# A change to a kernel

A Trainium2 kernel in Tile. Each change is traced through the code before it is run; then its result is given, and at the end why.

## The inputs

From the reference program:

~~~python
D_MODEL = 1024
BATCH = 1
SEQ = 256
DEPTH = 2
GRID_W = 64
CTX_LEN = 256
HEAD_DIM = D_MODEL // 16
FNET_GROUPS = 4
FNET_GROUP_DIM = D_MODEL // 8
FNET_WIDTH = FNET_GROUPS * FNET_GROUP_DIM
RET_HEADS = 4
RET_QK_DIM = HEAD_DIM
RET_V_DIM = 2 * HEAD_DIM
RET_CHUNK = 128
EVEN_SPLITS = (FNET_WIDTH,
               FNET_WIDTH + RET_HEADS * RET_QK_DIM,
               FNET_WIDTH + 2 * RET_HEADS * RET_QK_DIM,
               FNET_WIDTH + 2 * RET_HEADS * RET_QK_DIM + RET_HEADS * RET_V_DIM)
EVEN_IN_WIDTH = FNET_WIDTH + 2 * RET_HEADS * RET_QK_DIM + 2 * RET_HEADS * RET_V_DIM
EVEN_OUT_WIDTH = FNET_WIDTH + RET_HEADS * RET_V_DIM
DIFF_HEADS = 8
DIFF_V_DIM = 2 * HEAD_DIM
ODD_IN_WIDTH = 3 * DIFF_HEADS * 2 * HEAD_DIM
ODD_OUT_WIDTH = DIFF_HEADS * DIFF_V_DIM
Q_BLOCK = 128
ROPE_BASE = 10000.0
FFN_DIM = 256 * ((8 * D_MODEL // 3 + 255) // 256)
N_EXPERTS = 8
TOP_K = 2
EXPERT_DIM = 7 * D_MODEL // 2
N_MOD = 6
EPS = 1e-6
~~~

The reference program's inputs, by name, type and shape:

~~~text
x: float32 [1, 256, 1024]
c: float32 [1, 1024]
ctx: float32 [1, 256, 1024]
c_ctx: float32 [1024]
w_mod: float32 [2, 1024, 6144]
b_mod: float32 [2, 6144]
w_in_even: float32 [1, 1024, 2048]
w_out_even: float32 [1, 1024, 1024]
ret_decay_fwd: float32 [1, 4]
ret_decay_bwd: float32 [1, 4]
ffn_w1: float32 [1, 1024, 2816]
ffn_w3: float32 [1, 1024, 2816]
ffn_w2: float32 [1, 2816, 1024]
w_in_odd: float32 [1, 1024, 3072]
w_out_odd: float32 [1, 1024, 1024]
q_norm_gain: float32 [1, 64]
k_norm_gain: float32 [1, 64]
lambda_q1: float32 [1, 64]
lambda_k1: float32 [1, 64]
lambda_q2: float32 [1, 64]
lambda_k2: float32 [1, 64]
subln_gain: float32 [1, 128]
w_router: float32 [1, 1024, 8]
moe_w1: float32 [1, 8, 1024, 3584]
moe_w3: float32 [1, 8, 1024, 3584]
moe_w2: float32 [1, 8, 3584, 1024]
~~~

## The kernel

This version passes the check below. Parts that the changes do not touch are left out, as marked.

~~~python
import math
from collections import deque
from contextlib import ExitStack
import numpy as np
import concourse.bacc as bacc
import concourse.bass as bass
import concourse.tile as tile
from concourse import mybir
from concourse.bass_utils import run_bass_kernel_spmd
F32 = mybir.dt.float32
F32R = mybir.dt.float32r
U32 = mybir.dt.uint32
I32 = mybir.dt.int32
AF = mybir.ActivationFunctionType
ALU = mybir.AluOpType
AX = mybir.AxisListType
P = 128
D = 1024
KT = D // P
NC = 256
T = 512
FFN = 2816
NFT = FFN // P
EXP = 8
EDIM = 3584
NF = EDIM // 512
EPS = 1e-6
RAW, RAW0, RAWF, RAW2, RAW3, WS, WS2 = 4, 5, 6, 5, 2, 3, 1
LAM_INIT = 0.8 - 0.6 * float(np.exp(-0.3))
S_DEC, S_QG, S_QGS, S_KG, S_KGS, S_SUB, S_LAM, S_BMOD, S_C, S_WR = np.cumsum(
    [0, 8, 64, 64, 64, 64, 1, 4, 96, 16])
S_END = int(S_WR) + 64
C_ID, C_RC, C_RS, C_R, C_IO, C_TRI, C_END = np.cumsum([0, 128, 128, 128, 128, 128, 128])
def program(ctx, tc, a, out, upto=99, tap=None):
    nc = tc.nc
    V, S, G, TE = nc.vector, nc.scalar, nc.gpsimd, nc.tensor
    if tap is None:
        def tap(*_):
            pass
    def pool(name, bufs=1, **kw):
        return tc.tile_pool(name=name, bufs=bufs, **kw)
    ps = ctx.enter_context(pool("ps", 8, space=bass.MemoryType.PSUM))
    keep = ctx.enter_context(pool("keep"))
    rawp = ctx.enter_context(pool("raw", RAW))
    wsp = ctx.enter_context(pool("ws", WS))
    tmp = ctx.enter_context(pool("tmp", side="right"))
    early = ctx.enter_context(ExitStack())
    xs = [early.enter_context(pool("xc", side="right")).tile([P, KT, NC], F32, name="xc"),
          keep.tile([P, KT, NC], F32, name="xl")]
    def bank(name="ps"):
        return ps.tile([P, 512], F32, tag="ps", name=name)
    def t512(name):
        return tmp.tile([P, 512], F32, tag="t", name=name, bufs=6)
    def split(hi, lo, full, eng=None):
        S.copy(hi, full)
        (eng or V).tensor_tensor(lo, full, hi.bitcast(F32), op=ALU.subtract)
    def mm3(o, wh, wl, xh, xl, first, last, **kw):
        TE.matmul(o, wh, xh, start=first, stop=False, **kw)
        TE.matmul(o, wh, xl, start=False, stop=False, **kw)
        TE.matmul(o, wl, xh, start=False, stop=last, **kw)
    small = keep.tile([P, S_END], F32, name="small")
    nc.sync.dma_start(small, a["small"])
    const = keep.tile([P, C_END], F32, name="const")
    nc.scalar.dma_start(const, a["const"])
    for i in range(2):
        nc.scalar.dma_start(xs[i].rearrange("p k t -> p (k t)"), a["x"][i])
    ident = const[:, C_ID:C_ID + P]
    ones = keep.tile([P, P], F32, name="ones")
    V.memset(ones, 1.0)
    ring, pairs = [], [wsp] * WS
    def buffers(*pools):
        ring[:] = [p for p, n in pools for _ in range(n)]
    def load(src):
        p = ring.pop(0)
        ring.append(p)
        t = p.tile([P, 2048], F32, tag="raw", name="raw")
        nc.sync.dma_start(t, src)
        return t
    class Stream:
        def __init__(self, ahead):
            self.todo, self.ready, self.split_, self.ahead, self.eng = deque(), deque(), deque(), ahead, V
        def add(self, *srcs):
            self.todo.extend(srcs)
        def _more(self):
            t = load(self.todo.popleft())
            self.ready.extend((t, q) for q in range(2))
        def fetch(self, n=None):
            for _ in range(n or not self.ready):
                self._more()
        def prepare(self, n):
            while len(self.split_) < n and (self.ready or self.todo):
                self.fetch()
                t, q = self.ready.popleft()
                p = pairs.pop(0)
                pairs.append(p)
                hi = p.tile([P, 1024], F32R, tag="whi", name="whi")
                lo = p.tile([P, 1024], F32R, tag="wlo", name="wlo")
                split(hi, lo, t[:, 1024 * q:1024 * (q + 1)], self.eng)
                self.split_.append((hi, lo))
        def take(self, ahead=None):
            self.prepare(1 + (self.ahead if ahead is None else ahead))
            return self.split_.popleft()
    W = Stream(1)
    seq = [(e, f) for e in range(EXP) for f in range(NF)]
    def plan_experts():
        for i, at in enumerate(seq + [None]):
            srcs = [a[n][at] for n in ("moe_w1", "moe_w3") if at]
            if i:
                srcs.append(a["moe_w2"][seq[i - 1]])
            W.add(*(b[:, 2048 * h:2048 * (h + 1)] for b in srcs for h in range(2)))
    silu_c = keep.tile([P, KT, 32], F32, name="silu_c")
    V.memset(silu_c, 0.0)
    S.activation(silu_c[:, :, 0:2], small[:, S_C:S_C + 16].rearrange("p (k s) -> p k s", s=2), AF.Silu)
    mods = [keep.tile([P, 48, 2], F32, name=f"mods{l}") for l in range(2)]
    def adaln(l, chunks):
        last = None
        def done(c, row):
            pt = bank("pt")
            for b in range(4):
                TE.transpose(pt[:, P * b:P * (b + 1)], row[:, P * b:P * (b + 1)], ident)
            red = tmp.tile([P, 4, 2], F32, tag="red", name="red", bufs=2)
            V.tensor_reduce(red, pt.rearrange("p (b j s) -> p b s j", b=4, j=4)[:, :, 0:2, :],
                            axis=AX.X, op=ALU.add)
            m = mods[l][:, 4 * c:4 * c + 4, :]
            bm = small[:, S_BMOD + 48 * l + 4 * c:S_BMOD + 48 * l + 4 * c + 4]
            V.tensor_tensor(m, red, bm.unsqueeze(2).to_broadcast([P, 4, 2]), op=ALU.add)
            if c // 2 in (1, 4):
                V.tensor_scalar_add(m, m, 1.0)
        for c in chunks:
            pm = bank("pm")
            for half in range(2):
                w = load(a["w_mod"][l, c, half]).rearrange("p (k n) -> p k n", n=512)
                for j in range(4):
                    TE.matmul(pm[32 * j:32 * j + 32, :], silu_c[:, 4 * half + j, :], w[:, j, :],
                              start=half == 0, stop=half == 1)
                if half == 0:
                    if last:
                        done(*last)
                    yield
            row = t512("row")
            S.copy(row, pm)
            last = c, row
            yield
        done(*last)
        yield
    def run(steps, n=None):
        while n is None or n > 0:
            try:
                next(steps)
            except StopIteration:
                return
            if n is not None:
                n -= 1
    def mod(l, m, kt, s):
        return mods[l][:, 8 * m + kt, s:s + 1]
    def new_acc():
        return tmp.tile([P, T], F32, tag="acc", name="acc", bufs=1)
    def add_square(acc, kt, s, eng=V):
        c = slice(NC * s, NC * (s + 1))
        if kt == 0:
            S.activation(acc[:, c], xs[s][:, kt], AF.Square)
        else:
            sq = t512("sq")[:, :NC]
            S.activation(sq, xs[s][:, kt], AF.Square)
            eng.tensor_tensor(acc[:, c], acc[:, c], sq, op=ALU.add)
    def rsqrt(r, w, scale):
        h = tmp.tile([P, 8], F32, tag="rh", name="rh", bufs=2)[:, :w]
        g = tmp.tile([P, 8], F32, tag="rg", name="rg", bufs=2)[:, :w]
        V.tensor_scalar(h, r, scale, EPS, op0=ALU.mult, op1=ALU.add)
        yield
        V.tensor_scalar(r.bitcast(I32), h.bitcast(I32), -0.5, 1597463007.0, op0=ALU.mult, op1=ALU.add)
        yield
        for _ in range(3):
            V.tensor_mul(g, r, r)
            yield
            V.scalar_tensor_tensor(g, g, -0.5, h, op0=ALU.mult, op1=ALU.mult)
            yield
            V.scalar_tensor_tensor(r, g, 1.5, r, op0=ALU.add, op1=ALU.mult)
            yield
    class Rstd:
        def __init__(self, src, n, cols):
            self.m, self.n = cols // P, n
            self.pt = bank("pt")
            for i in range(self.m):
                TE.transpose(self.pt[:, P * i:P * (i + 1)], src[:, P * i:P * (i + 1)], ident)
        def root(self):
            m = self.m
            r = tmp.tile([P, 4], F32, tag="r4", name="r4", bufs=2)[:, :m]
            V.tensor_reduce(r, self.pt[:, :P * m].rearrange("p (m q) -> p m q", q=P), axis=AX.X, op=ALU.add)
            yield
            yield from rsqrt(r, m, 1.0 / self.n)
            self.r = r
        def chain(self):
            yield from self.root()
            m, r = self.m, self.r
            self.dg = t512("dg").rearrange("p (m q) -> p m q", q=P)[:, :m]
            V.tensor_tensor(self.dg, ident.unsqueeze(1).to_broadcast([P, m, P]),
                            r.unsqueeze(2).to_broadcast([P, m, P]), op=ALU.mult)
            yield
        def get(self):
            pr = bank("pr")[:, :P * self.m]
            TE.matmul(pr, ones, self.dg.rearrange("p m q -> p (m q)"), start=True, stop=True)
            return pr
    def rstd_of(src, n, cols):
        r = Rstd(src, n, cols)
        run(r.chain())
        yield
        yield r.get()
    def modulated(l, m, rstd, kts, kinds, hhi, hlo):
        for kt in kts:
            t = t512("nt")
            cs = [slice(NC * i, NC * (i + 1)) for i in range(len(kinds))]
            for c, s in zip(cs, kinds):
                V.scalar_tensor_tensor(t[:, c], xs[s][:, kt], mod(l, m + 1, kt, s), rstd[:, c],
                                       op0=ALU.mult, op1=ALU.mult)
                yield
            for c, s in zip(cs, kinds):
                shift = mod(l, m, kt, s)
                if kt % 2:
                    S.activation(t[:, c], t[:, c], AF.Identity, bias=shift)
                    S.copy(hhi[:, kt, c], t[:, c])
                    G.tensor_tensor(hlo[:, kt, c], t[:, c], hhi[:, kt, c].bitcast(F32), op=ALU.subtract)
                else:
                    S.activation(hhi[:, kt, c], t[:, c], AF.Identity, bias=shift)
                    V.scalar_tensor_tensor(hlo[:, kt, c], t[:, c], shift, hhi[:, kt, c].bitcast(F32),
                                           op0=ALU.add, op1=ALU.subtract)
                yield
    def together(a, b):
        for _ in a:
            next(b, None)
        run(b)
    def normed_by(acc, n, cols, filler, n1, n2):
        run(filler, n1)
        steps = rstd_of(acc, n, cols)
        next(steps)
        run(filler, n2)
        return next(steps)
    def half_norms(l, m, acc):
        steps = rstd_of(acc[:, :NC], D, NC)
        next(steps)
        hhi, hlo = yield
        rstd = next(steps)
        lat = Rstd(acc[:, NC:], D, NC)
        together(modulated(l, m, rstd, range(KT), (0,), hhi[:, :, :NC], hlo[:, :, :NC]), lat.chain())
        yield
        run(modulated(l, m, lat.get(), range(KT), (1,), hhi[:, :, NC:], hlo[:, :, NC:]))
        yield
    def residual(l, m, dt, po, acc, kinds=(0, 1), eng=V):
        for i, s in enumerate(kinds):
            V.scalar_tensor_tensor(xs[s][:, dt], po[:, NC * i:NC * (i + 1)], mod(l, m, dt, s), xs[s][:, dt],
                                   op0=ALU.mult, op1=ALU.add)
            if acc is not None:
                add_square(acc, dt, s, eng)
    def token_major(hhi, hlo, banks):
        banks.extend(bank("ptm") for _ in range(4))
        for q in range(4):
            wh, wl = W.take()
            for k2 in range(2):
                kt = 2 * q + k2
                c = slice(512 * k2, 512 * (k2 + 1))
                for tt, po in enumerate(banks):
                    tk = slice(P * tt, P * (tt + 1))
                    TE.matmul(po, hhi[:, kt, tk], wh[:, c], start=kt == 0, stop=False)
                    TE.matmul(po, hhi[:, kt, tk], wl[:, c], start=False, stop=False)
                    TE.matmul(po, hlo[:, kt, tk], wh[:, c], start=False, stop=kt == KT - 1)
                yield
    def transposed(po, w, hh, hl, off=0):
        wh, wl = w
        for kt in range(KT):
            c = slice(off + P * kt, off + P * (kt + 1))
            mm3(po, wh[:, c], wl[:, c], hh(kt), hl(kt), kt == 0, kt == KT - 1)
    W.add(*(a["w_in_even"][c, h] for c in (0, 1, 2) for h in range(2)))
    W.add(*(a["w_gate_even"][h] for h in range(2)))
    W.add(*(a["w_out_even"][h] for h in range(4)))
    raw0_st = ExitStack()
    raw0 = raw0_st.enter_context(pool("raw0", RAW0, reuse_waits="tile"))
    buffers((raw0, RAW0), (rawp, RAW))
    acc = new_acc()
    for s in range(2):
        for kt in range(KT):
            add_square(acc, kt, s)
    first = adaln(0, (0, 2))
    run(first, 3)
    steps = rstd_of(acc, D, T)
    next(steps)
    run(first)
    rstd = next(steps)
    W.fetch()
    second = adaln(0, (1, 3))
    ad0 = adaln(0, range(4, 12))
    act = early.enter_context(pool("act", side="right"))
    hhi = act.tile([P, KT, T], F32R, tag="hhi", name="hhi")
    hlo = act.tile([P, KT, T], F32R, tag="hlo", name="hlo")
    run(modulated(0, 0, rstd, range(4), (0, 1), hhi, hlo))
    fb, qb, vb = [], [], []
    fsteps = token_major(hhi, hlo, fb)
    run(fsteps, 2)
    run(second, 2)
    run(fsteps, 1)
    run(second)
    buffers((rawp, RAW))
    run(modulated(0, 0, rstd, range(4, 8), (0, 1), hhi, hlo))
    tap("h0_hi", hhi.bitcast(F32))
    tap("h0_lo", hlo.bitcast(F32))
    run(fsteps)
    raw0_st.close()
    with ExitStack() as st:
        mix = st.enter_context(pool("mix"))
        qz = {n: mix.tile([P, 4, T], F32R, name=f"qz{n}") for n in "hl"}
        for n in "hl":
            G.memset(qz[n].bitcast(F32), 0.0)
        kT = {n: mix.tile([P, 2, T], F32R, name=f"kT{n}") for n in "hl"}
        yf = mix.tile([P, 4, T], F32, name="yf")
        fch = mix.tile([P, 1280], F32R, tag="ath", name="fch")
        fcl = mix.tile([P, 1280], F32R, tag="atl", name="fcl")
        uh = mix.tile([P, 4, 512], F32R, tag="tok", name="uh", bufs=2)
        ul = mix.tile([P, 4, 512], F32R, tag="tok", name="ul", bufs=2)
        fc = load(a["four"])
        split(fch, fcl, fc[:, :1280])
        for tt, po in enumerate(fb):
# ... lines 321 to 323 left out
        def four_a(gr):
            ah = mix.tile([P, 2, T], F32R, tag="fah", name="fah")
            al = mix.tile([P, 2, T], F32R, tag="fal", name="fal")
            for s in range(2):
                pa = bank("pa")
                for t2 in range(2):
                    d = slice(P * gr, P * (gr + 1))
                    n = slice(512 * t2, 512 * (t2 + 1))
                    mm3(pa, uh[:, 2 * s + t2, d], ul[:, 2 * s + t2, d], fch[:, n], fcl[:, n], t2 == 0, t2 == 1)
                pv = pa.rearrange("p (c n) -> p c n", c=2)
                split(ah[:, :, NC * s:NC * (s + 1)], al[:, :, NC * s:NC * (s + 1)], pv)
            return ah, al
        def four_b(gr, ah, al):
            py = bank("py")
            for c in range(2):
                m = slice(1024 + P * c, 1024 + P * (c + 1))
                mm3(py, fch[:, m], fcl[:, m], ah[:, c], al[:, c], c == 0, c == 1)
            S.copy(yf[:, gr], py)
        qsteps = token_major(hhi, hlo, qb)
        run(qsteps, 2)
        run(ad0, 1)
        for gr in range(4):
            ab = four_a(gr)
            if gr < 3:
                run(qsteps, 2)
            run(ad0, 1 if gr < 3 else 2)
            four_b(gr, *ab)
        run(qsteps)
        tap("y0", yf)
        dec = small[:, S_DEC:S_DEC + 8]
        lg = mix.tile([P, 8], F32, name="lg")
        u = mix.tile([P, 8], F32, name="u")
        v2 = mix.tile([P, 8], F32, name="v2")
        w2 = mix.tile([P, 8], F32, name="w2")
        V.tensor_scalar_mul(u, dec, -1.0)
        V.tensor_tensor(u, u, dec, op=ALU.min)
# ... lines 360 to 371 left out
        masks = mix.tile([P, 4, 6, P], F32, name="masks")
        R = const[:, C_R:C_R + P]
        dist = mix.tile([P, 8, P], F32, tag="ath", name="dist")
# ... lines 375 to 380 left out
        for h in range(4):
            lf, lb = lg[:, h:h + 1], lg[:, 4 + h:5 + h]
            ex = mix.tile([P, 7, P], F32, tag="fah", name="ex")
# ... lines 384 to 399 left out
        tok = mix.tile([P, 4, 512], F32, tag="tok", name="qk", bufs=2)
        for tt, po in enumerate(qb):
            r = tok[:, tt]
            if tt < 2:
                S.copy(r, po)
                continue
            pv = po.rearrange("p (h d) -> p h d", d=64)
            rv = r.rearrange("p (h d) -> p h d", d=64)
            t = t512("rt")
            tv = t.rearrange("p (h d) -> p h d", d=64)
            V.tensor_tensor(rv, pv, rc[:, tt - 2].unsqueeze(1).to_broadcast([P, 8, 64]), op=ALU.mult)
            for hf in range(2):
                d, o = slice(32 * hf, 32 * hf + 32), slice(32 - 32 * hf, 64 - 32 * hf)
                V.tensor_tensor(tv[:, :, d], pv[:, :, o],
                                rs[:, tt - 2, d].unsqueeze(1).to_broadcast([P, 8, 32]), op=ALU.mult)
            G.tensor_add(r, r, t)
        def pair(i, pr):
            pt = bank("pt")
            c = slice(256 * i + P * pr, 256 * i + P * (pr + 1))
            for tt in range(4):
                TE.transpose(pt[:, P * tt:P * (tt + 1)], tok[:, tt, c], ident)
            if i == 1:
                S.mul(kT["h"][:, pr], pt, 0.125)
                V.scalar_tensor_tensor(kT["l"][:, pr], pt, 0.125, kT["h"][:, pr].bitcast(F32),
                                       op0=ALU.mult, op1=ALU.subtract)
            else:
                for j in range(2):
                    rows = slice(64 * j, 64 * j + 64)
                    split(qz["h"][rows, 2 * pr + j], qz["l"][rows, 2 * pr + j], pt[rows])
        vsteps = token_major(hhi, hlo, vb)
        run(vsteps, 2)
        run(ad0, 1)
        run(vsteps, 2)
        pair(0, 0)
        pair(1, 0)
        run(vsteps, 2)
        run(ad0, 1)
        pair(0, 1)
        pair(1, 1)
        run(vsteps)
        vh = mix.tile([P, 4, 512], F32R, tag="tok", name="vh", bufs=2)
        vl = mix.tile([P, 4, 512], F32R, tag="tok", name="vl", bufs=2)
        for tt, po in enumerate(vb):
            split(vh[:, tt], vl[:, tt], po)
        if upto <= 2:
            return
        oms = [mix.tile([P, 2, T], F32, tag=f"fa{n}", name=f"om{n}") for n in "hl"]
        spans = []
        for j in range(4):
            off = spans[-1][0].stop if spans else 0
            spans.append((slice(off, off + (T if j < 2 else NC)), 0 if j < 2 else NC))
        def scores(h):
            ah = mix.tile([P, 1536], F32R, tag="ath", name="ah")
            al = mix.tile([P, 1536], F32R, tag="atl", name="al")
            for j, (c, i0) in enumerate(spans):
# ... lines 455 to 461 left out
                if j % 2 == 0:
                    V.tensor_mul(t, pS, mk[:, P:P + n])
                else:
                    V.tensor_mul(t[:, :NC], pS[:, :NC], mk[:, :NC])
                    if n > NC:
# ... lines 467 to 470 left out
        def gate(h):
            pg = bank("pg")
            transposed(pg, W.take(), lambda k: hhi[:, k], lambda k: hlo[:, k])
            sg = t512("sg")
            S.activation(sg, pg, AF.Silu)
            return sg
        def mixed(h, ah, al, sg):
# ... lines 478 to 484 left out
            V.tensor_mul(om, po, sg)
            yield
            steps = rstd_of(sq, P, T)
            next(steps)
            yield
            V.tensor_mul(om, om, next(steps))
            yield
        last = iter(())
        for h in range(4):
            st_ = scores(h)
            run(last, 1)
            sg = gate(h)
            new = mixed(h, *st_, sg)
            run(new, 1)
            run(last)
            last = new
        mh = act.tile([P, KT, T], F32R, tag="hhi", name="mh")
        ml = act.tile([P, KT, T], F32R, tag="hlo", name="ml")
        for kt in range(4):
            split(mh[:, kt], ml[:, kt], yf[:, kt])
        run(ad0, 2)
        run(last, 1)
        run(ad0, 2)
        run(last)
        for kt in range(4, KT):
            split(mh[:, kt], ml[:, kt], oms[kt // 2 - 2][:, kt % 2])
# ... lines 511 to 514 left out
    sf = ctx.enter_context(ExitStack())
    rawf = sf.enter_context(pool("rawf", RAWF, reuse_waits="tile"))
    buffers((rawf, RAWF), (rawp, RAW))
    for g in range(2):
        W.add(a["ffn_13"][g])
# ... lines 520 to 531 left out
    for s in range(2):
        tk = slice(NC * s, NC * (s + 1))
        for i, w in enumerate(ws):
            po = bank("po")[:, :NC]
            transposed(po, w, lambda k: mh[:, k, tk], lambda k: ml[:, k, tk])
            residual(0, 2, KT - 2 + i, po, acc, (s,))
            if s == 1 and i == 0:
                norms = half_norms(0, 3, acc)
                run(norms, 1)
    tap("x0a0", xs[0])
    tap("x0a1", xs[1])
    if upto <= 4:
        return
    ad1 = adaln(1, range(0, 12))
    hhi = act.tile([P, KT, T], F32R, tag="hhi", name="hhi")
    hlo = act.tile([P, KT, T], F32R, tag="hlo", name="hlo")
    run(ad0)
    norms.send((hhi, hlo))
    acc = new_acc()
    fp = sf.enter_context(pool("ffn", 3))
    gg = []
    def ffn_hidden(ft):
        if ft >= NFT:
            return
        if ft % 2 == 0:
            gg.append(tuple(fp.tile([P, 2, T], F32R, tag=f"g{n}", name=f"g{n}") for n in "hl"))
        gh, gl = gg[-1]
        p1, p3 = bank("p1"), bank("p3")
        if ft == 0:
            ws = [W.take() for _ in range(2)]
            for s in range(2):
                tk = slice(NC * s, NC * (s + 1))
                for kt in range(KT):
                    for po, (wh, wl) in zip((p1, p3), ws):
                        c = slice(P * kt, P * (kt + 1))
                        mm3(po[:, tk], wh[:, c], wl[:, c], hhi[:, kt, tk], hlo[:, kt, tk], kt == 0, kt == KT - 1)
                run(norms, 1)
        else:
            for po in (p1, p3):
                transposed(po, W.take(), lambda k: hhi[:, k], lambda k: hlo[:, k])
        sl = t512("sl")
        S.activation(sl, p1, AF.Silu)
        V.tensor_mul(sl, sl, p3)
        split(gh[:, ft % 2], gl[:, ft % 2], sl)
    ffn_hidden(0)
    ffn_hidden(1)
    NG = NFT // 2
    for g in range(NG):
        ffn_hidden(2 * g + 2)
        gh, gl = gg[g]
        if g == NG - 3:
            buffers((rawp, RAW))
        if g == NG - 1:
            ws = [W.take() for _ in range(2)]
            for s in range(2):
                tk = slice(NC * s, NC * (s + 1))
                for dt in range(KT):
# ... lines 589 to 593 left out
                    residual(0, 5, dt, po, acc, (s,))
                    if s == 1 and dt == 3:
                        norms = half_norms(1, 0, acc)
                        run(norms, 1)
            break
        for dt in range(KT):
            if dt % 4 == 0:
                wh, wl = W.take()
            po = bank("po")
            for k in range(2):
                c = slice(256 * (dt % 4) + P * k, 256 * (dt % 4) + P * (k + 1))
                mm3(po, wh[:, c], wl[:, c], gh[:, k], gl[:, k], k == 0, k == 1)
            residual(0, 5, dt, po, None)
        if g > 0:
            run(ad1, 1)
        ffn_hidden(2 * g + 3)
    tap("x0b0", xs[0])
    tap("x0b1", xs[1])
    if upto <= 5:
        return
    sf.close()
    for g in range(4):
        W.add(*(a["w_in_odd"][i, g] for i in ((0, 1, 2) if g else (1, 0, 2))))
    W.add(*(a["w_out_odd"][g] for g in range(4)))
    hhi = act.tile([P, KT, T], F32R, tag="hhi", name="hhi")
    hlo = act.tile([P, KT, T], F32R, tag="hlo", name="hlo")
    run(ad1, 3)
    norms.send((hhi, hlo))
    with ExitStack() as st:
        at = st.enter_context(pool("att"))
        lp = at.tile([P, 2], F32, name="lp")
        for i in range(2):
            V.tensor_mul(lp[:, i:i + 1], small[:, S_LAM + 2 * i:S_LAM + 2 * i + 1],
                         small[:, S_LAM + 2 * i + 1:S_LAM + 2 * i + 2])
        pl = bank("pl")
        TE.matmul(pl[:, 0:2], ones, lp, start=True, stop=True)
        le = at.tile([P, 2], F32, name="le")
        S.activation(le, pl[:, 0:2], AF.Exp)
        lam = at.tile([P, 1], F32, name="lam")
# ... lines 633 to 635 left out
        sub = at.tile([P, 1], F32, name="sub")
        V.tensor_scalar_mul(sub, small[:, S_SUB:S_SUB + 1], 1.0 - LAM_INIT)
        tabs = {}
        for nm, o in (("q", S_QG), ("k", S_KG)):
            t = at.tile([P, 2, 2, 64], F32, name=f"tab_{nm}")
            for i, (cc, g0) in enumerate(((C_RC, o), (C_RS, o + 64))):
                V.tensor_tensor(t[:, i], const[:, cc:cc + P].rearrange("p (t d) -> p t d", t=2),
                                small[:, g0:g0 + 64].unsqueeze(1).to_broadcast([P, 2, 64]), op=ALU.mult)
            tabs[nm] = t
        qzs = [{n: at.tile([P, 2, 2, NC], F32R, name=f"qz{n}{i}") for n in "hl"} for i in range(2)]
# ... lines 646 to 648 left out
        oh = at.tile([P, KT, NC], F32R, name="oh")
        ol = at.tile([P, KT, NC], F32R, name="ol")
        def proj_halves(done):
            ws = [W.take() for _ in range(2)]
            for half in range(2):
                pb = bank("pp")
                for kt in range(KT):
                    wh, wl = ws[kt // 4]
                    c = slice(256 * (kt % 4), 256 * (kt % 4 + 1))
                    for i in range(2):
                        po = pb[:, 256 * i:256 * (i + 1)]
                        tk = slice(NC * half + P * i, NC * half + P * (i + 1))
                        kw = dict(skip_group_check=True)
                        TE.matmul(po, hhi[:, kt, tk], wh[:, c], start=kt == 0 and i == 0, stop=False, **kw)
                        TE.matmul(po, hhi[:, kt, tk], wl[:, c], start=False, stop=False, **kw)
                        TE.matmul(po, hlo[:, kt, tk], wh[:, c], start=False, stop=kt == KT - 1 and i == 1, **kw)
                if half == 0:
                    first = pb
                    yield
            done(0, first)
            done(1, pb)
            yield
        def proj(tiles, done):
            banks = [bank("pp") for _ in range(len(tiles) // 2)]
            for q in range(2):
                wh, wl = W.take()
                for k4 in range(4):
                    kt = 4 * q + k4
                    c = slice(256 * k4, 256 * (k4 + 1))
                    for i, tt in enumerate(tiles):
                        po = banks[i // 2][:, 256 * (i % 2):256 * (i % 2 + 1)]
                        tk = slice(P * tt, P * (tt + 1))
                        f, e = kt == 0 and i % 2 == 0, kt == KT - 1 and i % 2 == 1
                        kw = dict(skip_group_check=True)
                        TE.matmul(po, hhi[:, kt, tk], wh[:, c], start=f, stop=False, **kw)
                        TE.matmul(po, hhi[:, kt, tk], wl[:, c], start=False, stop=False, **kw)
                        TE.matmul(po, hlo[:, kt, tk], wh[:, c], start=False, stop=e, **kw)
                    if kt % 2:
                        yield
            for i, po in enumerate(banks):
                done(tiles[2 * i] // 2, po)
        def normed(nm, half, po):
            sq = t512("sq")
            S.activation(sq, po, AF.Square)
            ss = tmp.tile([P, 8], F32, tag="ss", name="ss", bufs=2)
# ... lines 694 to 715 left out
        def heads(r):
            pt = bank("pt")
            for h in range(2):
                for i in range(2):
                    TE.transpose(pt[:, P * (2 * h + i):P * (2 * h + i + 1)],
                                 r[:, 256 * i + P * h:256 * i + P * (h + 1)], ident)
            return pt.rearrange("p (h t) -> p h t", h=2)
        class Group:
            def __init__(self, g):
                self.kT = {n: at.tile([P, 2, T], F32R, tag=f"kT{n}", name=f"kT{n}", bufs=2) for n in "hl"}
                self.v = {n: at.tile([P, 4, 256], F32R, tag=f"v{n}", name=f"v{n}", bufs=2) for n in "hl"}
                self.qz = qzs[g % 2]
                self.r = {}
                self.q = proj(range(2, 4), lambda half, po: self.norm("q", half, po))
                norm_k = lambda half, po: self.norm("k", half, po)
                self.k = proj(range(4), norm_k) if g else proj_halves(norm_k)
                self.vs = proj(range(4), self.values)
            def norm(self, nm, half, po):
                self.r[nm, half] = normed(nm, half, po)
            def values(self, half, po):
                pv = po.rearrange("p (t c) -> p t c", t=2)
                split(self.v["h"][:, 2 * half:2 * half + 2], self.v["l"][:, 2 * half:2 * half + 2], pv)
            def keys(self, half):
                pt = heads(self.r["k", half])
                tk = slice(NC * half, NC * (half + 1))
                split(self.kT["h"][:, :, tk], self.kT["l"][:, :, tk], pt)
            def queries(self):
                pt = heads(self.r["q", 1])
                for m in range(2):
                    rows = slice(64 * m, 64 * m + 64)
                    hi = self.qz["h"][rows, :, m]
                    S.mul(hi, pt[rows], 0.125)
                    V.scalar_tensor_tensor(self.qz["l"][rows, :, m], pt[rows], 0.125, hi.bitcast(F32),
                                           op0=ALU.mult, op1=ALU.subtract)
        class Attend:
            def __init__(self, g, grp):
                self.g, self.grp, self.probs = g, grp, {}
                self.aT = [None, None]
                self.po = None
            def scores(self, h, qt):
                es, rs_ = [], []
                qz, kT = self.grp.qz, self.grp.kT
                for m in range(2):
# ... lines 759 to 761 left out
                    mx = tmp.tile([P, 1], F32, tag="mx", name="mx", bufs=4)
                    V.tensor_reduce(mx, pS, axis=AX.X, op=ALU.max, negate=True)
                    ex = t512("ex")
                    sm = tmp.tile([P, 1], F32, tag="sm", name="sm", bufs=4)
# ... lines 766 to 773 left out
            def turn(self, h, qt):
                if qt == 0:
                    self.aT[h] = {n: at.tile([P, 4, NC], F32R, tag=f"aT{n}", name=f"aT{n}", bufs=2) for n in "hl"}
                pt = bank("pt")
                for kt in range(4):
                    TE.transpose(pt[:, P * kt:P * (kt + 1)], self.probs[h, qt][:, P * kt:P * (kt + 1)], ident)
                qs = slice(P * qt, P * (qt + 1))
                split(self.aT[h]["h"][:, :, qs], self.aT[h]["l"][:, :, qs], pt.rearrange("p (k q) -> p k q", k=4))
            def mix(self, h):
                if h == 0:
                    self.po = bank("po")
                e = slice(P * h, P * (h + 1))
                v, aT = self.grp.v, self.aT[h]
                for kt in range(4):
                    mm3(self.po[:, NC * h:NC * (h + 1)], v["h"][:, kt, e], v["l"][:, kt, e],
                        aT["h"][:, kt], aT["l"][:, kt], kt == 0, kt == 3)
# ... lines 790 to 868 left out
        early.close()
        raw2 = ctx.enter_context(pool("raw2", RAW2, side="right", reuse_waits="tile"))
        W.fetch(len(W.todo))
        buffers((raw2, RAW2), (rawp, RAW))
# ... lines 873 to 882 left out
        cst = keep.tile([P, EXP], F32, name="cst")
# ... lines 884 to 914 left out
        def part(j, dt):
            wh, wl = ws[dt // 4]
            c = slice(512 * j + P * (dt % 4), 512 * j + P * (dt % 4 + 1))
            po = pos[dt // 2][:, NC * (dt % 2):NC * (dt % 2 + 1)]
            f, e = j == 0 and dt % 2 == 0, j == 1 and dt % 2 == 1
            kw = dict(skip_group_check=True)
            TE.matmul(po, wh[:, c], oh[:, 6 + j], start=f, stop=False, **kw)
            TE.matmul(po, wh[:, c], ol[:, 6 + j], start=False, stop=False, **kw)
            TE.matmul(po, wl[:, c], oh[:, 6 + j], start=False, stop=e, **kw)
        def sums(dt):
            if dt % 4 == 0:
                for tt in range(2):
                    xT[tt, dt // 4] = bank("xT")
            for tt in range(2):
                x_ = xs[1][:, dt, P * tt:P * (tt + 1)]
                TE.matmul(pl[:, 8 * tt:8 * (tt + 1)], x_, wr[:, dt], start=dt == tt == 0, stop=dt == KT - 1 and tt == 1,
                          skip_group_check=True)
                TE.transpose(xT[tt, dt // 4][:, P * (dt % 4):P * (dt % 4 + 1)], x_, ident)
# ... lines 933 to 950 left out
        for tt in range(2):
# ... lines 952 to 962 left out
    W.ahead = WS + WS2 - 1
    mo = ctx.enter_context(pool("moe"))
    rstd = mo.tile([P, 2], F32, name="rstd")
    V.tensor_copy(rstd, pss[:, 0:2])
    run(rsqrt(rstd, 2, 1.0 / D))
    lg2 = mo.tile([P, 2, EXP], F32, name="lg2")
    for tt in range(2):
# ... lines 970 to 973 left out
    m8 = mo.tile([P, 2, 8], F32, name="m8")
    ix = mo.tile([P, 2, 8], U32, name="ix")
    fx = mo.tile([P, 2, 8], F32, name="fx")
    for tt in range(2):
# ... lines 978 to 980 left out
    ohs = [mo.tile([P, 2, EXP], F32, name=f"oh{i}") for i in range(2)]
    sel = mo.tile([P, 2, EXP], F32, name="sel")
# ... lines 983 to 992 left out
    rk = mo.tile([P, 2, EXP], F32, name="rk")
    V.scalar_tensor_tensor(rk, pk[:, 0:16].rearrange("p (t e) -> p t e", t=2), 1.0, sel, op0=ALU.add, op1=ALU.mult)
    V.tensor_scalar_add(rk, rk, -1.0)
    def one_hots(dst, base, experts):
        for e in experts:
            for tt in range(2):
                if base:
                    V.tensor_scalar(dst[:, tt, e], io, float(base), rk[:, tt, e:e + 1],
                                    op0=ALU.add, op1=ALU.is_equal)
                else:
                    V.tensor_scalar(dst[:, tt, e], io, rk[:, tt, e:e + 1], None, op0=ALU.is_equal)
    hot = mo.tile([P, 2, EXP, P], F32R, name="hot")
    one_hots(hot, 0, range(2))
    tm = {n: mo.tile([P, 2, D], F32R, name=f"tm{n}") for n in "hl"}
    for b in range(2):
        for tt in range(2):
# ... lines 1009 to 1013 left out
    comb = mo.tile([P, 2, EXP], F32, name="comb")
    most_i = mo.tile([P, 1], I32, name="most_i")
    def gates():
        one_hots(hot, 0, range(2, EXP))
        g2 = mo.tile([P, 2, 2], F32, name="g2")
# ... lines 1019 to 1023 left out
        for tt in range(2):
# ... lines 1025 to 1028 left out
        for tt in range(2):
            TE.matmul(pc[:, 0:8], ones, sel[:, tt], start=tt == 0, stop=tt == 1)
        mc = mo.tile([P, 1], F32, name="mc")
        V.tensor_reduce(mc, pc[:, 0:8], axis=AX.X, op=ALU.max)
        V.tensor_copy(most_i, mc)
    pT = mo.tile([P, 2, NC], F32R, name="pT")
    gs = mo.tile([P, EXP], F32, name="gs")
    def slots_back(p2):
        pt = bank("pt")
        for i in range(4):
            e, tt = 2 * p2 + i // 2, i % 2
            TE.transpose(pt[:, P * i:P * (i + 1)], hot[:, tt, e].bitcast(F32), ident)
        S.copy(pT, pt.rearrange("p (e t) -> p e t", e=2))
        pg = bank("pg")
        for e in range(2):
            for tt in range(2):
                TE.matmul(pg[:, e:e + 1], hot[:, tt, 2 * p2 + e].bitcast(F32), comb[:, tt, 2 * p2 + e:2 * p2 + e + 1],
                          start=tt == 0, stop=tt == 1)
        V.tensor_copy(gs[:, 2 * p2:2 * p2 + 2], pg[:, 0:2])
    ep = ctx.enter_context(pool("exp"))
    def gather(p2, eng=G):
        res = {n: ep.tile([P, KT, 2 * P], F32R, tag=f"x{n}", name=f"x{n}") for n in "hl"}
# ... lines 1051 to 1068 left out
    def experts(x0, then=None):
        xg, py, gTs = {}, {}, {}
        def hidden(po, e):
            c = slice(P * (e % 2), P * (e % 2 + 1))
            xh, xl = xg[e // 2]["h"], xg[e // 2]["l"]
            for q in range(4):
                wh, wl = W.take()
                for k2 in range(2):
                    kt = 2 * q + k2
                    w = slice(512 * k2, 512 * (k2 + 1))
                    TE.matmul(po, xh[:, kt, c], wh[:, w], start=kt == 0, stop=False)
                    TE.matmul(po, xh[:, kt, c], wl[:, w], start=False, stop=False)
                    TE.matmul(po, xl[:, kt, c], wh[:, w], start=False, stop=kt == KT - 1)
        def turn(i, sl):
            pt = bank("pt")
            for k in range(4):
                TE.transpose(pt[:, P * k:P * (k + 1)], sl[:, P * k:P * (k + 1)], ident)
            gT = {n: ep.tile([P, 4, P], F32R, tag=f"g{n}", name=f"g{n}") for n in "hl"}
            split(gT["h"], gT["l"], pt.rearrange("p (k s) -> p k s", k=4))
            gTs[i] = gT
# ... lines 1089 to 1101 left out
        def rows(e):
            yh = ep.tile([P, D], F32R, tag="yh", name="yh")
            yl = ep.tile([P, D], F32R, tag="yl", name="yl")
            for n in range(2):
                c = slice(512 * n, 512 * (n + 1))
                S.mul(yh[:, c], py[e][n], gs[:, e:e + 1])
                V.scalar_tensor_tensor(yl[:, c], py[e][n], gs[:, e:e + 1], yh[:, c].bitcast(F32),
                                       op0=ALU.mult, op1=ALU.subtract)
            return yh, yl
        def scatter(e, yh, yl):
            for dt in range(KT):
                po = bank("po")[:, :NC]
                c = slice(P * dt, P * (dt + 1))
                TE.matmul(po, yh[:, c], pT[:, e % 2], start=True, stop=False)
                TE.matmul(po, yl[:, c], pT[:, e % 2], start=False, stop=True)
                residual(1, 5, dt, po, None, (1,))
# ... lines 1118 to 1140 left out
        turn(len(seq) - 1, prev)
        finish(len(seq) - 1)
        scatter(EXP - 1, *rows(EXP - 1))
    experts(gather(0, V), gates)
    most = nc.values_load(most_i[0:1, 0:1], min_val=0, max_val=NC)
    with tc.If(most > P):
        one_hots(hot, P, range(EXP))
        plan_experts()
        experts(gather(0))
    nc.sync.dma_start(out, xs[1].rearrange("p k t -> p (k t)"))
def constants():
    c = np.zeros((P, C_END), np.float32)
    c[:, C_ID:C_ID + P] = np.eye(P)
    tok = np.arange(256)
    inv = 10000.0 ** (-np.arange(16) / 16)
    ang = np.concatenate([(tok // 64)[:, None] * inv, (tok % 64)[:, None] * inv], 1)
    cos, sin = np.cos(ang), np.sin(ang)
    rc = np.concatenate([cos, cos], 1).reshape(2, P, 64)
    rs = np.concatenate([-sin, sin], 1).reshape(2, P, 64)
    c[:, C_RC:C_RC + P] = rc.transpose(1, 0, 2).reshape(P, P)
    c[:, C_RS:C_RS + P] = rs.transpose(1, 0, 2).reshape(P, P)
    i = np.arange(P)
    c[:, C_R:C_R + P] = i[None, :] - i[:, None]
    c[:, C_IO:C_IO + P] = i[None, :]
    c[:, C_TRI:C_TRI + P] = i[:, None] < i[None, :]
    f = np.zeros((P, 2048), np.float32)
    n = np.arange(256)
    th = 2 * np.pi * ((n[:, None] * n[None, :]) % 256) / 256
    cs = np.concatenate([np.cos(th), np.sin(th)], 1).reshape(2, P, 512)
    f[:, :1024] = cs.transpose(1, 0, 2).reshape(P, 1024)
    th = 2 * np.pi * ((i[:, None] * i[None, :]) % P) / P
    sc = 1.0 / math.sqrt(256 * 128)
    f[:, 1024:1152] = sc * np.cos(th)
    f[:, 1152:1280] = -sc * np.sin(th)
    return c, f
def lay_out(inputs):
    g = {k: np.asarray(v) for k, v in inputs.items()}
    def cont(v):
        return np.ascontiguousarray(v)
    def kmajor(w, halves=2):
        n = w.shape[1] // 512
        k = KT // halves
        return cont(w.reshape(halves, k, P, n, 512).transpose(3, 0, 2, 1, 4)).reshape(n, halves, P, k * 512)
    def cmajor(w):
        n = w.shape[1] // 256
        return cont(w.reshape(KT, P, n, 2, P).transpose(2, 1, 3, 0, 4)).reshape(n, P, 2048)
    m = {}
    xa = np.concatenate([g["ctx"][0], g["x"][0]], 0)
    m["x"] = cont(xa.reshape(2, NC, KT, P).transpose(0, 3, 2, 1)).reshape(2, P, KT * NC)
    s = np.zeros((P, S_END), np.float32)
    s[:, S_DEC:S_DEC + 4] = g["ret_decay_fwd"][0]
    s[:, S_DEC + 4:S_DEC + 8] = g["ret_decay_bwd"][0]
# ... lines 1193 to 1196 left out
    s[:, S_SUB] = g["subln_gain"][0]
    for j, n in enumerate(("lambda_q1", "lambda_k1", "lambda_q2", "lambda_k2")):
        s[:64, S_LAM + j] = g[n][0]
    s[:, S_BMOD:S_BMOD + 96] = g["b_mod"].reshape(2, 48, P).transpose(2, 0, 1).reshape(P, 96)
    cc = np.stack([g["c_ctx"], g["c"][0]], 1)
    s[:, S_C:S_C + 16] = cc.reshape(KT, P, 2).transpose(1, 0, 2).reshape(P, 16)
    s[:, S_WR:S_WR + 64] = g["w_router"][0].reshape(KT, P, EXP).transpose(1, 0, 2).reshape(P, 64)
    m["small"] = s
    m["const"], m["four"] = constants()
    m["w_mod"] = np.stack([kmajor(g["w_mod"][l]) for l in range(2)])
    m["w_in_even"] = kmajor(g["w_in_even"][0][:, :1536])
    m["w_gate_even"] = cmajor(g["w_in_even"][0][:, 1536:])
    m["w_out_even"] = cmajor(g["w_out_even"][0])
    w13 = [g[n][0].reshape(KT, P, NFT, P).transpose(2, 1, 0, 3).reshape(NFT, P, 1, D) for n in ("ffn_w1", "ffn_w3")]
    m["ffn_13"] = np.concatenate(w13, 2).reshape(NFT, P, 2 * D)
    m["ffn_2"] = cont(g["ffn_w2"][0].reshape(FFN // 256, 2, P, KT, P).transpose(0, 2, 3, 1, 4)).reshape(-1, P, 2048)
    m["w_in_odd"] = cont(g["w_in_odd"][0].reshape(KT, P, 3, 4, 256).transpose(2, 3, 1, 0, 4)).reshape(3, 4, P, 2048)
    m["w_out_odd"] = cont(g["w_out_odd"][0].reshape(4, 2, P, 2, 512).transpose(0, 2, 3, 1, 4)).reshape(4, P, 2048)
    for n in ("moe_w1", "moe_w3"):
        m[n] = cont(g[n][0].reshape(EXP, KT, P, NF, 512).transpose(0, 3, 2, 1, 4)).reshape(EXP, NF, P, 4096)
    m["moe_w2"] = cont(g["moe_w2"][0].reshape(EXP, NF, 4, P, D).transpose(0, 1, 3, 2, 4)).reshape(EXP, NF, P, 4096)
    return m
def kernel(**inputs):
    arrays = lay_out(inputs)
    nc = bacc.Bacc("TRN2", target_bir_lowering=False, num_devices=1)
    a = {n: nc.dram_tensor(n, v.shape, F32, kind="ExternalInput").ap() for n, v in arrays.items()}
    out = nc.dram_tensor("out", (P, KT * NC), F32, kind="ExternalOutput").ap()
    with tile.TileContext(nc) as tc, ExitStack() as ctx:
        program(ctx, tc, a, out)
    r = run_bass_kernel_spmd(nc, [arrays], core_ids=[0])
    y = np.asarray(r.results[0]["out"]).reshape(P, KT, NC)
    return np.ascontiguousarray(y.transpose(2, 1, 0)).reshape(1, NC, D)
~~~

## The check

Each version is built for the chip and then run in the instruction-level simulator with its race detector on. The run must end, and the outputs must be finite and agree with the reference within bounds. A version can fail by a data race, a semaphore race, a deadlock, NaN or inf, wrong values, a read of memory that it has not written, or a refusal by the build. The simulator fills memory that was never written with NaN and refuses most reads of bytes that still belong to an earlier tile. Tile gives a tile its slot at its first write; tiles of one tag take their slots in the order in which the code first writes them, while other ready work may be reordered; a deadlock over slots is found when the kernel is built. The race detector takes semaphore waits and drains, with what follows from them, as order. Queue order serves between TensorE's matmuls and transposes, except in the row-tile case below; on another engine it does not order a compute instruction's write after an earlier compute instruction's read, whatever the distance. It also counts as data races, when nothing orders them, two engines on one PSUM bank and 32-partition quadrant, reads included; two matmuls from different row tiles of one tiling mode into one bank and quadrant; and two Pool instructions in which different Q7 cores both read or both write the same 16 partitions, the cores being counted from each operand's start partition. A wait on an engine's compute instruction covers its earlier compute instructions. Most reads of SBUF or PSUM bytes last written under another tensor's name are refused, padding included.

## Change 1, to the kernel above

~~~diff
--- before.py
+++ after.py
@@ -25,7 +25,7 @@
 EDIM = 3584
 NF = EDIM // 512
 EPS = 1e-6
-RAW, RAW0, RAWF, RAW2, RAW3, WS, WS2 = 4, 5, 6, 5, 2, 3, 1
+RAW, RAW0, RAWF, RAW2, RAW3, WS, WS2 = 4, 6, 6, 5, 2, 3, 1
 LAM_INIT = 0.8 - 0.6 * float(np.exp(-0.3))
 S_DEC, S_QG, S_QGS, S_KG, S_KGS, S_SUB, S_LAM, S_BMOD, S_C, S_WR = np.cumsum(
     [0, 8, 64, 64, 64, 64, 1, 4, 96, 16])
@@ -60,10 +60,10 @@
         TE.matmul(o, wl, xh, start=False, stop=last, **kw)
     small = keep.tile([P, S_END], F32, name="small")
     nc.sync.dma_start(small, a["small"])
+    nc.sync.dma_start(xs[0].rearrange("p k t -> p (k t)"), a["x"][0])
     const = keep.tile([P, C_END], F32, name="const")
     nc.scalar.dma_start(const, a["const"])
-    for i in range(2):
-        nc.scalar.dma_start(xs[i].rearrange("p k t -> p (k t)"), a["x"][i])
+    nc.scalar.dma_start(xs[1].rearrange("p k t -> p (k t)"), a["x"][1])
     ident = const[:, C_ID:C_ID + P]
     ones = keep.tile([P, P], F32, name="ones")
     V.memset(ones, 1.0)
@@ -112,33 +112,34 @@
     V.memset(silu_c, 0.0)
     S.activation(silu_c[:, :, 0:2], small[:, S_C:S_C + 16].rearrange("p (k s) -> p k s", s=2), AF.Silu)
     mods = [keep.tile([P, 48, 2], F32, name=f"mods{l}") for l in range(2)]
-    def adaln(l, chunks):
-        last = None
+    for l in range(2):
+        for m in (1, 4):
+            b = small[:, S_BMOD + 48 * l + 8 * m:S_BMOD + 48 * l + 8 * (m + 1)]
+            V.tensor_scalar_add(b, b, 1.0)
+    def adaln(l, blocks, ahead=0):
+        loaded, todo = deque(), deque(blocks)
         def done(c, row):
             pt = bank("pt")
-            for b in range(4):
+            for b in range(2):
                 TE.transpose(pt[:, P * b:P * (b + 1)], row[:, P * b:P * (b + 1)], ident)
-            red = tmp.tile([P, 4, 2], F32, tag="red", name="red", bufs=2)
-            V.tensor_reduce(red, pt.rearrange("p (b j s) -> p b s j", b=4, j=4)[:, :, 0:2, :],
+            red = tmp.tile([P, 2, 2], F32, tag="red", name="red", bufs=2)
+            V.tensor_reduce(red, pt[:, :256].rearrange("p (b j s) -> p b s j", b=2, j=4)[:, :, 0:2, :],
                             axis=AX.X, op=ALU.add)
-            m = mods[l][:, 4 * c:4 * c + 4, :]
-            bm = small[:, S_BMOD + 48 * l + 4 * c:S_BMOD + 48 * l + 4 * c + 4]
-            V.tensor_tensor(m, red, bm.unsqueeze(2).to_broadcast([P, 4, 2]), op=ALU.add)
-            if c // 2 in (1, 4):
-                V.tensor_scalar_add(m, m, 1.0)
-        for c in chunks:
+            bm = small[:, S_BMOD + 48 * l + 2 * c:S_BMOD + 48 * l + 2 * c + 2]
+            V.tensor_tensor(mods[l][:, 2 * c:2 * c + 2, :], red, bm.unsqueeze(2).to_broadcast([P, 2, 2]), op=ALU.add)
+        last = None
+        for c in blocks:
+            while todo and len(loaded) <= ahead:
+                loaded.append(load(a["w_mod"][l, todo.popleft()]))
+            w = loaded.popleft().rearrange("p (k n) -> p k n", n=256)
             pm = bank("pm")
-            for half in range(2):
-                w = load(a["w_mod"][l, c, half]).rearrange("p (k n) -> p k n", n=512)
-                for j in range(4):
-                    TE.matmul(pm[32 * j:32 * j + 32, :], silu_c[:, 4 * half + j, :], w[:, j, :],
-                              start=half == 0, stop=half == 1)
-                if half == 0:
-                    if last:
-                        done(*last)
-                    yield
+            for k in range(KT):
+                j = k % 4
+                TE.matmul(pm[32 * j:32 * j + 32, :256], silu_c[:, k, :], w[:, k, :], start=k < 4, stop=k >= 4)
+            if last:
+                done(*last)
             row = t512("row")
-            S.copy(row, pm)
+            S.copy(row[:, :256], pm[:, :256])
             last = c, row
             yield
         done(*last)
@@ -263,7 +264,8 @@
                     TE.matmul(po, hhi[:, kt, tk], wh[:, c], start=kt == 0, stop=False)
                     TE.matmul(po, hhi[:, kt, tk], wl[:, c], start=False, stop=False)
                     TE.matmul(po, hlo[:, kt, tk], wh[:, c], start=False, stop=kt == KT - 1)
-                yield
+                    if tt % 2:
+                        yield
     def transposed(po, w, hh, hl, off=0):
         wh, wl = w
         for kt in range(KT):
@@ -279,27 +281,32 @@
     for s in range(2):
         for kt in range(KT):
             add_square(acc, kt, s)
-    first = adaln(0, (0, 2))
-    run(first, 3)
+    first = adaln(0, (0, 4))
+    run(first, 2)
     steps = rstd_of(acc, D, T)
     next(steps)
     run(first)
     rstd = next(steps)
     W.fetch()
-    second = adaln(0, (1, 3))
-    ad0 = adaln(0, range(4, 12))
+    second = adaln(0, (1, 5, 2, 6, 3, 7), 2)
+    ad0 = adaln(0, range(8, 24))
     act = early.enter_context(pool("act", side="right"))
     hhi = act.tile([P, KT, T], F32R, tag="hhi", name="hhi")
     hlo = act.tile([P, KT, T], F32R, tag="hlo", name="hlo")
-    run(modulated(0, 0, rstd, range(4), (0, 1), hhi, hlo))
     fb, qb, vb = [], [], []
     fsteps = token_major(hhi, hlo, fb)
-    run(fsteps, 2)
-    run(second, 2)
-    run(fsteps, 1)
-    run(second)
+    for k2 in range(4):
+        run(modulated(0, 0, rstd, range(2 * k2, 2 * k2 + 2), (0, 1), hhi, hlo))
+        if k2 < 3:
+            run(fsteps, 2)
+            run(second, 2)
+            run(fsteps, 1)
+            if k2 == 2:
+                run(second)
+            else:
+                run(second, 0)
+            run(fsteps, 1)
     buffers((rawp, RAW))
-    run(modulated(0, 0, rstd, range(4, 8), (0, 1), hhi, hlo))
     tap("h0_hi", hhi.bitcast(F32))
     tap("h0_lo", hlo.bitcast(F32))
     run(fsteps)
@@ -340,12 +347,12 @@
                 mm3(py, fch[:, m], fcl[:, m], ah[:, c], al[:, c], c == 0, c == 1)
             S.copy(yf[:, gr], py)
         qsteps = token_major(hhi, hlo, qb)
-        run(qsteps, 2)
+        run(qsteps, 4)
         run(ad0, 1)
         for gr in range(4):
             ab = four_a(gr)
             if gr < 3:
-                run(qsteps, 2)
+                run(qsteps, 4)
             run(ad0, 1 if gr < 3 else 2)
             four_b(gr, *ab)
         run(qsteps)
@@ -427,12 +434,12 @@
                     rows = slice(64 * j, 64 * j + 64)
                     split(qz["h"][rows, 2 * pr + j], qz["l"][rows, 2 * pr + j], pt[rows])
         vsteps = token_major(hhi, hlo, vb)
-        run(vsteps, 2)
+        run(vsteps, 4)
         run(ad0, 1)
-        run(vsteps, 2)
+        run(vsteps, 4)
         pair(0, 0)
         pair(1, 0)
-        run(vsteps, 2)
+        run(vsteps, 4)
         run(ad0, 1)
         pair(0, 1)
         pair(1, 1)
@@ -542,11 +549,12 @@
     tap("x0a1", xs[1])
     if upto <= 4:
         return
-    ad1 = adaln(1, range(0, 12))
+    ad1 = adaln(1, range(24))
     hhi = act.tile([P, KT, T], F32R, tag="hhi", name="hhi")
     hlo = act.tile([P, KT, T], F32R, tag="hlo", name="hlo")
+    run(ad0, 2)
+    norms.send((hhi, hlo))
     run(ad0)
-    norms.send((hhi, hlo))
     acc = new_acc()
     fp = sf.enter_context(pool("ffn", 3))
     gg = []
@@ -604,8 +612,7 @@
                 c = slice(256 * (dt % 4) + P * k, 256 * (dt % 4) + P * (k + 1))
                 mm3(po, wh[:, c], wl[:, c], gh[:, k], gl[:, k], k == 0, k == 1)
             residual(0, 5, dt, po, None)
-        if g > 0:
-            run(ad1, 1)
+        run(ad1, 1)
         ffn_hidden(2 * g + 3)
     tap("x0b0", xs[0])
     tap("x0b1", xs[1])
@@ -617,8 +624,9 @@
     W.add(*(a["w_out_odd"][g] for g in range(4)))
     hhi = act.tile([P, KT, T], F32R, tag="hhi", name="hhi")
     hlo = act.tile([P, KT, T], F32R, tag="hlo", name="hlo")
-    run(ad1, 3)
+    run(ad1, 1)
     norms.send((hhi, hlo))
+    run(ad1, 1)
     with ExitStack() as st:
         at = st.enter_context(pool("att"))
         lp = at.tile([P, 2], F32, name="lp")
@@ -1203,7 +1211,7 @@
     s[:, S_WR:S_WR + 64] = g["w_router"][0].reshape(KT, P, EXP).transpose(1, 0, 2).reshape(P, 64)
     m["small"] = s
     m["const"], m["four"] = constants()
-    m["w_mod"] = np.stack([kmajor(g["w_mod"][l]) for l in range(2)])
+    m["w_mod"] = cont(g["w_mod"].reshape(2, KT, P, 24, 256).transpose(0, 3, 2, 1, 4)).reshape(2, 24, P, 2048)
     m["w_in_even"] = kmajor(g["w_in_even"][0][:, :1536])
     m["w_gate_even"] = cmajor(g["w_in_even"][0][:, 1536:])
     m["w_out_even"] = cmajor(g["w_out_even"][0])
~~~

### Trace

1. Hunks in order.
   - RAW0 goes 5 to 6: one more 8 KiB slot in pool raw0.
   - x[0] moves to the sync queue, into `xs[0]`. x[1] stays on scalar.
   - New `tensor_scalar_add(b, b, 1.0)` works in place on `small`, for m = 1 and 4 of both layers.
   - `adaln` takes 256-column blocks (24 per layer), one load per block, with a prefetch deque. `pm` and `pt` use 256 columns, `red` is [P,2,2], and there is one yield per block plus a final one.
   - `token_major` yields twice per kt, so 16 steps.
   - The start is rescheduled: `first` is (0,4), `second` is (1,5,2,6,3,7), and `modulated` is interleaved.
   - The qsteps and vsteps counts are doubled.
   - The ad0, ad1 and norms.send order and counts change.
   - The host layout of w_mod changes.

2. Space for raw0. While it is open, about 48 (raw0) + 32 (raw) + 24 (ws) + 8 (xc) + 32 (act) + about 15 (tmp) + about 15 (keep) gives about 174 KiB. The Trainium skill's SBUF page gives about 208 KiB usable. The extra slot fits.

3. Is x[0] still waited for? `xs[0]` is a tile, and `add_square` reads it as one. Tile tracks the DMA's write whichever queue issues it, so the Square waits on that DMA.

4. Is the bias change equivalent? `b` covers 8 columns at 8m of layer l, fp32 in SBUF on VectorE. For m=1 that is columns 8..15, and block c reads columns 2c..2c+1, so blocks 4..7 get the +1. The old test `c // 2 in (1, 4)` gave the same set. `small` was written by its DMA, and Tile orders the in-place write before the later reads. Last trip: l=1, m=4 is 48+32..48+40, inside 96.

5. Block arithmetic. `w` is 2048 wide, viewed as k=8, n=256. Host side, (2,8,128,24,256) is transposed to (2,24,128,8,256), so block c, partition p, k, n matches. For k=0..3 the matmuls start quadrants j=0..3; for k=4..7 they accumulate and stop. Each j has its own 32-partition quadrant, so by the Trainium skill's PSUM page a start clears only its own quadrant's bits. The quadrants are column tiles, not row tiles, so no row-tile conflict arises.

6. `done` for a block. Two transposes fill pt columns 0..255 from row columns 0..255, which `S.copy(row[:, :256], pm[:, :256])` wrote. The view splits 256 = 2·4·32, and s 0:2 is kept. `red` [P,2,2] plus the broadcast bias goes to `mods[:, 2c:2c+2, :]`. Shapes agree, and no unwritten column of row or pt is read.

7. Prefetch. With ahead=2, `len(loaded) <= ahead` fills to three loads, then pops one. `first` and `second` load into raw0 and raw with 10 buffers in all, so three held at once do not exhaust the ring.

8. When does each block's `done` run? Inside the loop, `if last: done(*last)` runs in the step of the following block. Therefore after n steps only n-1 blocks are in `mods`.
   For `first`: step 1 issues block 0; step 2 issues block 4 and does done(0); `run(first)` does done(4). So mods columns 0,1 and 8,9 are written.

9. First trip, k2=0. `modulated(..., range(0, 2))` reads `mod(l, m + 1, kt, s)`, columns 8,9, and shift columns 0,1. All are written. `run(fsteps, 2)` is kt 0. `run(second, 2)`: step 1 issues block 1 with last None; step 2 issues block 5 and does done(1), writing columns 2,3. Block 5 is left in `last`. Then `run(fsteps, 1)`, and, since k2 is not 2, `run(second, 0)`.

10. Does `run(second, 0)` advance anything? `while n is None or n > 0` with n=0 is false at once, so it is a no-op. done(5) has not been traced.

11. Second trip, k2=1. `modulated(..., range(2, 4))` starts at kt=2. `mod(0, 1, 2, s)` is `mods[0][:, 10, s]`, and kt=3 uses column 11. Block 5 is the only writer of columns 10..11, through done(5). That runs only in the third step of `second`, inside this trip's `run(second, 2)`, after `modulated`. Is there another writer? `mods` is a keep tile with no memset, and done(0), done(4) and done(1) wrote columns 0,1,8,9,2,3 only. Nothing fills 10..11 before the VectorE `scalar_tensor_tensor` reads them as a pointer scalar. Tile takes dependencies in traced order, so it would even hold the later write behind this read. The read therefore meets never-written bytes on every schedule.

12. Third trip. Before k2=2, steps 3 and 4 of `second` issued 2 and 6, doing done(5) and done(2). `modulated(range(4, 6))` needs block 6 for columns 12,13, and it is pending again. The same fault recurs. For k2=3, `run(second, 2)` and the full `run(second)` at k2=2 have finished blocks 3 and 7.

13. Remaining counts. qsteps takes 4+12 = 16 of 16 steps. ad0 takes 1+3+2 = 6, then 2, then 4, giving 12 before lines left out; `run(ad0, 2)` reaches at least 14. done(19) is step 13, so norms.send's m=3,4 is covered. ad1 makes 10 steps over g=0..9 plus 1; done(7) is step 9, so m=0,1 of layer 1 is written before that send. Later ad1 consumption lies in lines left out.

14. Weighing. Layout, bias, PSUM quadrants, space and later counts close. The certain fault is the read of `mods[0]` columns 10 and 11 ahead of done(5), because the pending block is not flushed by `run(second, 0)`. It comes early and does not depend on timing. Those bytes hold the simulator's NaN fill, so NaN would spread through hhi if the read itself were let through. The forecast is a read of never-written memory, with NaN as the nearest alternative naming.

Verdict before the run: it reads memory that it has not written, or goes out of bounds (chance of passing: 3 in 100).

### Result

The version read memory that it had not written, or went out of bounds.

~~~text
RuntimeError: Attempt to read data for sbuf tensor mods0_86 (id: 12) accessed memory that's uninitialized
~~~

## Trying a fix

Steps 10 to 12 found this fault. The tensor `mods0_86` in the message is `mods[0]`, whose columns 10 and 11 await `done(5)`; the name carries no column. `run(second, 0)` must become one real step, which also lets `done(6)` precede the third trip.

~~~diff
--- before.py
+++ after.py
@@ -305,5 +305,5 @@
                 run(second)
             else:
-                run(second, 0)
+                run(second, 1)
             run(fsteps, 1)
     buffers((rawp, RAW))
~~~

After three steps blocks 1 and 5 are in `mods`; after six, blocks 2, 6 and 3 as well. The last `run(second)` does `done(7)` before k2=3 and before raw0 closes. Four fb banks, `pr`, one pm and one pt need seven of eight PSUM banks. At most three raw tiles of `second` are held at once. `ad0` and `ad1` keep the kernel's old step totals, so left-out lines likely still fit. The remaining risk is a second fault that the early stop hid. Chance of passing: 88 in 100.

The patched version passed the check.

The patched version passed in the simulator; it was not run on a chip. The patch cures the fault: one edited line serves both early trips, so the reads of block 6's columns are mended too. Nothing of the change is undone, but its two blocks a trip shift: blocks 2, 3 and 7 are issued a trip earlier. One forecast sentence is false: "The last `run(second)` does `done(7)`". The preceding `run(second, 2)` does it, as the seventh step, and `run(second)` then finds nothing left.

## Why change 1 failed

The rule is the check's own: a VectorE read of SBUF bytes that nothing has written is refused, and those bytes hold NaN. The passing kernel had the same lag of one item in `adaln`. What protected it was that `run(first)` and `run(second)` ran to the end, final `done(*last)` included, before the matching `modulated`.

A chip would be harmed (not run): by the code, the scale operand would be whatever SBUF held.

The trace in hindsight. The forecast was right. Step 11 decided it, on the count of steps 8 to 10, and step 12 rightly shows the same lag for block 6 and columns 12,13. The result settles that the read itself is refused before NaN reaches `hhi`. Recounting gives 16 token_major steps, 12 then 14 ad0 steps, and 10 then 11 ad1 steps, as step 13 has them. That step leaves the later ad1 steps to left-out lines; the first error came too early to test them, and the patched version then ran through them and passed.

To carry over. When a generator that finishes each item one step late is rescheduled into smaller interleaved runs, count which item is still pending at each consumer and check that the step which finishes it precedes the read; a run of zero steps flushes nothing.
